# A change to a kernel

A Trainium2 kernel in raw Bass. Each change is traced through the code before it is run; then its result is given, and at the end why.

## The inputs

From the reference program:

~~~python
D_MODEL = 1024
BATCH = 1
SEQ = 256
DEPTH = 1
CHUNK = 64
N_META = 16
Q_BLOCK = 128
N_PAD = Q_BLOCK - N_META
PREFIX = N_PAD + N_META
MIX_WIDTH = D_MODEL
RET_HEADS = 4
RET_DV = (MIX_WIDTH // 2) // RET_HEADS
RET_DK = RET_DV // 2
FOX_HEADS = 8
FOX_DH = (MIX_WIDTH // 2) // FOX_HEADS
D_FF = 2816
CONV_W = 3
ROPE_BASE = 10000.0
EPS = 1e-6
NEG = -1e30
RET_QK = RET_HEADS * RET_DK
RET_V = RET_HEADS * RET_DV
FOX_W = FOX_HEADS * FOX_DH
SPLIT_POINTS = (RET_QK, 2 * RET_QK, 2 * RET_QK + RET_V, 2 * RET_QK + 2 * RET_V,
                2 * RET_QK + 2 * RET_V + FOX_W, 2 * RET_QK + 2 * RET_V + 2 * FOX_W,
                2 * RET_QK + 2 * RET_V + 3 * FOX_W)
IN_WIDTH = 2 * RET_QK + 2 * RET_V + 3 * FOX_W + FOX_HEADS
DEPTH_2 = 2
SB_HEADS = 8
SB_HEAD_DIM = 64
SB_WIDTH = SB_HEADS * SB_HEAD_DIM
CONV_CH = D_MODEL // 2
CONV_K = 31
NORM_EPS = 1e-6
LN_EPS = 1e-5
IN_SIZES = [SB_WIDTH, SB_WIDTH, SB_WIDTH, CONV_CH, CONV_CH, D_MODEL, D_MODEL]
def setup_inputs(seed=0):
    out = dict(first_inputs(seed))
    for name, value in second_inputs(seed + 1).items():
        if name != "x":
            out[name + "_2"] = value
    return out
def setup_inputs(seed=0):
    import zlib
    import numpy as np
    out = dict(_drawn_inputs(seed))
    spreads = {}
    factors = {'ret_norm_g': 5.411,
     'ffn_norm_g': 3.419,
     'conv_b': 5.02,
     'conv_b_2': 3.576,
     'conv_ln_b_2': 6.626}
    for name, (base, spread) in spreads.items():
        noise = np.random.default_rng([zlib.crc32(name.encode()), seed]).standard_normal(out[name].shape)
        drawn = base * np.exp(spread * noise) if base else spread * noise
        out[name] = __import__('jax').numpy.asarray(drawn.astype(out[name].dtype))
    for name, factor in factors.items():
        out[name] = (out[name] * factor).astype(out[name].dtype)
    return out
~~~

## The kernel

This version passes the check below. Parts that the changes do not touch are left out, as marked.

~~~python
from contextlib import ExitStack
import numpy as np
import concourse.bass as bass
from concourse import mybir
F32 = mybir.dt.float32
F32R = mybir.dt.float32r
ALU = mybir.AluOpType
ACT = mybir.ActivationFunctionType
P = 128
D = 1024
DC = D // P
SEQ, META = 256, 16
T = META + SEQ
# ... lines 14 to 16 left out
RET_H, RET_DK, RET_DV, CHUNK = 4, 64, 128, 64
FOX_H, FOX_DH = 8, 64
# ... lines 19 to 23 left out
G_LAST, G_FIRST_LAST = 2 + 3 * LAYERS, 3 + 3 * LAYERS
PAD = 112
EPS, LN_EPS, NEG, HIDDEN = 1e-6, 1e-5, -1e30, -2.0 ** 103
S8 = DC * P
# ... lines 28 to 48 left out
PRM_G = 0
# ... lines 50 to 55 left out
PRM_LNB = PRM_LNG + LAYERS * CC
PRM_N = PRM_LNB + LAYERS * CC
o = 0
SC1 = {}
for name, n in [("later", T), ("mask", FOX_MASK), ("dist", RETW), ("cos", T), ("sin", T), ("prob", 2 * FOX_W),
                ("probT", 2 * FOX_W), ("decay", 2 * RETW), ("qz", CC * P), ("wff", DC * FOX_H), ("wffg", DC * FOX_H),
                ("fbias", 1), ("lf", 3 * P), ("mx", 6), ("nmx", 4), ("rsum", 4), ("rinv", 4)]:
    SC1[name] = (o, n)
    o += n
# ... lines 65 to 70 stand in the diff
for name, n in [("kpad", CC * 384), ("u", CC * (CONV_K - 1 + T)), ("y", CC * T), ("keep", 2 * SBW),
                ("attn", 2 * SBW)]:
    SC2[name] = (o, n)
    o += n
# ... lines 75 to 100 left out
FOX_AT = [6, 8, 10, 12, 14]
# ... lines 102 to 104 left out
FV, FQ, FK, RQ, RK, RV, RG = 0, 4, 5, 12, 14, 16, 20
ROTQ, ROTK, RET_O, RET_DECAY, RET_SQ = 0, 2, 12, 4, 8
SPARE_SUM, SPARE_MASK = 8, 9
VV, QQ, GSB, GCV = 0, 4, 8, 16
def build(nc, hT, meta2, w8, w11, wff, fbias, prm_d, cst1_d, cst_d, outT):
    ctx = ExitStack()
    with ctx:
        def sb(name, shape, dt=F32):
            return ctx.enter_context(nc.sbuf_tensor(name, shape, dt))
        def sem(name):
            return ctx.enter_context(nc.semaphore(name))
        raw = sb("raw", [P, 4, S11])
        whi = sb("whi", [P, 4, S11], F32R)
        wlo = sb("wlo", [P, 4, S11], F32R)
        h = sb("h", [P, DC, T])
        xh = sb("xh", [P, DC, T], F32R)
        xl = sb("xl", [P, DC, T], F32R)
        ax = sb("ax", [P, FC, 2, T], F32R)
        ah, al = ax[:, :, 0, :], ax[:, :, 1, :]
        proj = sb("proj", [P, 24, T])
# ... lines 125 to 131 left out
        acc = sb("acc", [P, T])
        sq = sb("sq", [P, 2, T])
        rinv = sb("rinv", [P, T])
# ... lines 135 to 139 left out
        def s1(name):
            a, n = SC1[name]
            return scr[:, a:a + n]
# ... lines 143 to 145 left out
        later, fmask, dist, cos, sin = (s1(x) for x in ("later", "mask", "dist", "cos", "sin"))
        fmaskr = ax[:, SPARE_MASK:SPARE_MASK + 2, :, :].rearrange("p c s t -> p (c s t)")[:, 0:FOX_MASK]
        csumr = ax[0:P, SPARE_SUM, 0, :]
        prob, probT, decay_a = (s1(x).rearrange("p (b n) -> p b n", b=2) for x in ("prob", "probT", "decay"))
        prob_tail = s1("prob")[:, 0:T]
        qz = s1("qz").rearrange("p (c n) -> p c n", c=CC)
        decay_b = proj[:, RET_DECAY:RET_DECAY + 4, :].rearrange("p c t -> p (c t)")[:, 0:2 * RETW].rearrange("p (b n) -> p b n", b=2)
# ... lines 153 to 159 stand in the diff
        u = s2("u").rearrange("p (c n) -> p c n", c=CC)
        y = s2("y").rearrange("p (c n) -> p c n", c=CC)
        keep, attn = (s2(x).rearrange("p (b n) -> p b n", b=2) for x in ("keep", "attn"))
        gate = s2("gate").rearrange("p (b n) -> p b n", b=2)
# ... lines 164 to 167 left out
        W = [ctx.enter_context(nc.psum_tensor(f"W{i}", [P, 512], F32)) for i in range(4)]
        XP = ctx.enter_context(nc.psum_tensor("XP", [P, 2, 512], F32))
        XQ = ctx.enter_context(nc.psum_tensor("XQ", [P, 2, 512], F32))
        X = [XP[:, 0, :], XP[:, 1, :], XQ[:, 0, :], XQ[:, 1, :]]
        fox_out = XQ[:, :, FOX_W:]
        tail_out = XQ[:, 1, FOX_W:].rearrange("p (c h q) -> p c h q", c=CC, h=2)
        raw_landed = [sem(f"raw_landed{j}") for j in range(4)]
        hi_ready = [sem(f"hi_ready{j}") for j in range(4)]
        lo_ready = [sem(f"lo_ready{j}") for j in range(4)]
        mm_done = sem("mm_done")
        evac_done = sem("evac_done")
        xh_ready, xl_ready = sem("xh_ready"), sem("xl_ready")
        sq_ready, acc_done = sem("sq_ready"), sem("acc_done")
        acc_zero = sem("acc_zero")
        stat_mm, var_ready, sqrt_ready, r_ready = (sem(x) for x in ("stat_mm", "var_ready", "sqrt_ready", "r_ready"))
        conv_ready, act_ready = sem("conv_ready"), sem("act_ready")
        prod_ready, half_added = sem("prod_ready"), sem("half_added")
# ... lines 185 to 202 stand in the diff
        gain_step, gain_ready = sem("gain_step"), sem("gain_ready")
        fin_zero, fin_sq, fin_add, fin_mm, fin_var, fin_sqrt, fin_ready, fin_h = (
            sem(x) for x in ("fin_zero", "fin_sq", "fin_add", "fin_mm", "fin_var", "fin_sqrt", "fin_ready", "fin_h"))
        meta_sq, meta_sum, meta_h, meta_hi, meta_lo = (
            sem(x) for x in ("meta_sq", "meta_sum", "meta_h", "meta_hi", "meta_lo"))
        wo_half = sem("wo_half")
        glu_sig, u_ready, conv_step = (sem(x) for x in ("glu_sig", "u_ready", "conv_step"))
        v2_mm, v2_ready = sem("v2_mm"), sem("v2_ready")
        z_mm, soft_step, keep_ready, cum_mm, attn_ready, o_mm, o_hi, o_lo, hide_ready, tap_first = (
            sem(x) for x in ("z_mm", "soft_step", "keep_ready", "cum_mm", "attn_ready", "o_mm", "o_hi", "o_lo",
                             "hide_ready", "tap_first"))
        ln_step, ln_sum, ln_mm, ln_cent, ln_sq, ln_var, ln_sqrt, ln_rcp, ln_norm, ln_silu, s_hi, s_lo = (
            sem(x) for x in ("ln_step", "ln_sum", "ln_mm", "ln_cent", "ln_sq", "ln_var", "ln_sqrt", "ln_rcp", "ln_norm",
                             "ln_silu", "s_hi", "s_lo"))
        sig_ready, mix_ready, mix_hi, mix_lo = (
            sem(x) for x in ("sig_ready", "mix_ready", "mix_hi", "mix_lo"))
        out_ready, out_sent = sem("out_ready"), sem("out_sent")
# ... lines 220 to 229 left out
        def _(sp):
            def load(g, src, j, cols, first=False):
                if not first:
                    sp.wait_ge(hi_ready[j], g)
                    sp.wait_ge(lo_ready[j], g)
                sp.dma_start(raw[:, j, 0:cols], src).then_inc(raw_landed[j], 16)
            def slab8(n):
                return w8[bass.ds(n, 1), :, :].rearrange("a p c -> p (a c)")
            def slab11(n):
                return w11[bass.ds(n, 1), :, :].rearrange("a p c -> p (a c)")
            def loads(n, g, slab, first_slab, cols):
# ... lines 241 to 252 stand in the diff
            load(0, slab8(3), 3, S8, first=True)
            sp.dma_start(scr[:, 0:SC1_CONST], cst1_d).then_inc(c1_landed, 16)
            sp.dma_start(m2[:, :, :], meta2).then_inc(m2_landed, 16)
            sp.dma_start(prm[:, PRM_CW1:], prm_d[:, PRM_CW1:]).then_inc(taps_landed, 16)
            loads(N_QKV1 - 1, 1, slab8, W8_QKV1 + 4, S8)
            loads(N_WO, G_WO1, slab8, W8_WO1, S8)
            loads(N_UP, G_UP1, slab8, W8_UP1, S8)
            loads(N_DN, G_DN1, slab11, 0, S11)
            with sp.Fori(0, LAYERS) as l:
                g, n8, n11 = G_LAYER + PER_LAYER * l, W8_LAYER + W8_PER * l, W11_LAYER + W11_PER * l
                loads(N_UP, g + L_UPA, slab8, n8 + W8_UPA, S8)
# ... lines 264 to 271 left out
            for m in range(0, DC, 2):
                sp.wait_ge(out_ready, m + 2)
                sp.dma_start(outT[:, m:m + 2, :], h[:, m:m + 2, META:T]).then_inc(out_sent, 16)
            sp.wait_ge(out_sent, 16 * DC // 2)
        @block.gpsimd
        def _(pool):
            def lo(g, j, cols):
                pool.wait_ge(hi_ready[j], g + 1)
                pool.tensor_tensor(wlo[:, j, 0:cols], raw[:, j, 0:cols], whi[:, j, 0:cols].bitcast(F32),
                                   ALU.subtract).then_inc(lo_ready[j], 1)
            def los(n, g, kind):
                cols, slots = kind
                with pool.Fori(0, n) as i:
                    for j in slots:
                        lo(g + i, j, cols)
# ... lines 287 to 294 stand in the diff
            pool.tensor_copy(selr[:, :], ident[0:P, 0:FOX_H]).then_inc(sel_step, 1)
            pool.wait_ge(sel_step, 1)
            pool.tensor_copy(selr[FOX_LO, :], ident[FOX_LO, FOX_LO]).then_inc(sel_step, 1)
            pool.wait_ge(sel_step, 2)
            pool.tensor_copy(tailr[:, :].rearrange("p (h q) -> p h q", h=FOX_H),
                             selr[:, :].bitcast(F32).rearrange("p (h q) -> p h q", q=1).to_broadcast(
                                 [P, FOX_H, T - 2 * P])).then_inc(mask_ready, 1)
            pool.memset(qz[:, :, :], 0.0).then_inc(qz_zero, 1)
            pool.wait_ge(c1_landed, 16)
# ... lines 304 to 316 left out
        def _(act):
            def hi(g, j, cols, first=False):
                act.wait_ge(raw_landed[j], 16 * g + 16)
                if not first:
                    act.wait_ge(mm_done, 4 * g + j - 3)
                act.activation(whi[:, j, 0:cols], raw[:, j, 0:cols], ACT.Copy).then_inc(hi_ready[j], 1)
            def hi_ahead(g, j, own, nxt):
                dg, slot, cols, _ = ahead(j, own, nxt)
# ... lines 325 to 331 left out
            def square(p, m, b, t=0):
                act.activation(sq[:, b, t:], h[:, bass.ds(m, 1), t:], ACT.Square).then_inc(sq_ready, 1)
            def ffn_up(g, f, p, own, nxt, conv=False, t=0, fin=False):
                ta = T_A if conv else t
                def group(i, own, nxt, first=False):
                    for j in range(4):
# ... lines 338 to 342 left out
                        if j % 2 == 0 and conv:
                            act.wait_ge(evac_done, 4 * (g + i) + j + 1)
                            act.activation(actv[:, b, t:], gate[:, b, t:T], ACT.Identity,
                                           scale=prm[:, bass.ds(PRM_CW1 + CONV_W * c, 1)],
                                           bias=prm[:, bass.ds(PRM_CB1 + c, 1)]).then_inc(cv_first, 1)
# ... lines 348 to 416 left out
            def first_out_proj(g, p, t):
# ... lines 418 to 428 left out
                tail(5)
                hi_ahead(g + 1, 2, K8D, K8D)
                hi_ahead(g + 1, 3, K8D, K8D)
# ... lines 432 to 448 stand in the diff
                act.activation(vT[0:r, b, :], X[bank][0:r, :], ACT.Copy).then_inc(vt_ready, 1)
            def tail_query(c):
                act.wait_ge(evac_done, FQ + 2 * c + 1)
                act.wait_ge(qz_zero, 1)
                for half in range(2):
                    p0, q0, w = 64 * half, 2 * (T - 2 * P) * c + (T - 2 * P) * half, T - 2 * P
                    act.activation(qz[p0:p0 + 64, c, q0:q0 + w], proj[p0:p0 + 64, FQ + 2 * c, 2 * P:T],
                                   ACT.Copy).then_inc(qz_ready, 1)
# ... lines 457 to 466 left out
            def fox_probT(i):
                act.wait_ge(ft_mm, i + 1)
                if i == TAIL:
                    act.activation(probT[:, 0, :], X[2][:, 0:FOX_W], ACT.Copy).then_inc(ft_ready, 1)
                else:
                    act.activation(probT, XQ[:, :, 0:FOX_W], ACT.Copy).then_inc(ft_ready, 1)
            def fox_hi(i):
                act.wait_ge(fo_mm, i + 1)
                if i == TAIL:
                    for half in range(2):
                        p0 = 64 * half
                        act.activation(ah[p0:p0 + 64, CC:DC, 2 * P:T], tail_out[p0:p0 + 64, :, half, :],
                                       ACT.Copy).then_inc(fo_hi, 1)
                else:
                    act.activation(ah[:, CC + i, 0:2 * P].rearrange("p (b n) -> p b n", b=2), fox_out,
                                   ACT.Copy).then_inc(fo_hi, 1)
            def ret_decay(hd):
                if hd == 0:
                    act.wait_ge(c1_landed, 16)
# ... lines 486 to 489 left out
            def ret_vT(hd):
# ... lines 491 to 493 left out
                act.activation(vT2[:, hd, :], X[2][:, 0:3 * P], ACT.Copy).then_inc(rt_ready, 1)
            def ret_square(hd):
                act.wait_ge(ro_mm, hd + 1)
                act.activation(proj[:, RET_O + hd, :], X[3][:, 0:T], ACT.Copy).then_inc(ro_copy, 1)
# ... lines 498 to 504 stand in the diff
                if s == TURN_V + 1:
                    for b, bank in enumerate((0, 1, 3)):
                        values_on_tokens(b, bank)
                if RET_T < s <= RET_T + RET_H:
                    ret_vT(s - RET_T - 1)
                hi_ahead(s // 4, s % 4, K8A, K8A)
                if s == 2:
# ... lines 512 to 521 stand in the diff
                    tail_query(FOX_AT.index(s))
                if s - 4 in FOX_AT:
                    fox_hi(FOX_AT.index(s - 4))
                if s in (RET_S - 1, RET_S):
# ... lines 526 to 529 left out
                if RET_V < s <= RET_V + RET_H:
# ... lines 531 to 535 left out
            act.wait_ge(evac_done, 4 * N_QKV1)
            act.activation(proj[:, RG:RG + 4, :], proj[:, RG:RG + 4, :], ACT.Silu).then_inc(rg_ready, 1)
            hi_ahead(G_WO1, 1, K8D, K8D)
            for hd in range(RET_H):
                act.wait_ge(ro_ready, hd + 1)
                act.activation(ah[:, hd, :], proj[:, RET_O + hd, :], ACT.Copy).then_inc(ro_hi, 1)
# ... lines 542 to 546 left out
            def mixer(g, l, p, t):
                def first_tap(c):
                    act.wait_ge(u_ready, CC * l + c + 1)
                    act.activation(y[:, c, :], u[:, c, 0:T], ACT.Identity,
                                   scale=prm[:, PRM_CW2 + CC * CONV_K * l + CONV_K * c:PRM_CW2 + CC * CONV_K * l + CONV_K * c + 1],
                                   bias=prm[:, PRM_CB2 + CC * l + c:PRM_CB2 + CC * l + c + 1]).then_inc(tap_first, 1)
# ... lines 553 to 609 left out
                for c in range(CC):
                    act.wait_ge(ln_norm, CC * l + c + 1)
                    act.activation(y[:, c, :], y[:, c, :], ACT.Silu, scale=prm[:, PRM_LNG + CC * l + c:PRM_LNG + CC * l + c + 1],
                                   bias=prm[:, PRM_LNB + CC * l + c:PRM_LNB + CC * l + c + 1]).then_inc(ln_silu, 1)
# ... lines 614 to 640 left out
        def _(dve):
            def lo_ahead(g, j, own, nxt):
                dg, slot, cols, pools = ahead(j, own, nxt)
                if slot not in pools:
                    dve.wait_ge(hi_ready[slot], g + dg + 1)
                    dve.tensor_tensor(wlo[:, slot, 0:cols], raw[:, slot, 0:cols], whi[:, slot, 0:cols].bitcast(F32),
                                      ALU.subtract).then_inc(lo_ready[slot], 1)
            def norm_factor(p, t=0, fin=False):
                dve.wait_ge(stat_mm, p + 1)
                dve.tensor_scalar(rinv[:, t:], X[3][:, t:T], 1.0 / D, EPS * EPS if fin else EPS, ALU.mult,
                                  ALU.add).then_inc(var_ready, 1)
                if fin:
                    dve.wait_ge(fin_mm, 1)
                    dve.tensor_scalar(fin_r[:, T_B:], X[2][:, T_B:T], 1.0 / D, EPS, ALU.mult, ALU.add).then_inc(fin_var, 1)
                dve.wait_ge(sqrt_ready, p + 1)
                dve.reciprocal(rinv[:, t:], rinv[:, t:]).then_inc(r_ready, 1)
            def scaled(out, bank, n, t=0):
                dve.wait_ge(mm_done, n)
                return dve.tensor_tensor(out, W[bank][:, t:T], rinv[:, t:], ALU.mult)
            def take_lo(p, m, t=0):
                dve.wait_ge(xh_ready, split_base(p) + m + 1)
                dve.scalar_tensor_tensor(xl[:, bass.ds(m, 1), t:], h[:, bass.ds(m, 1), t:],
                                         prm[:, bass.ds(PRM_G + 8 * p + m, 1)],
                                         xh[:, bass.ds(m, 1), t:].bitcast(F32), ALU.mult, ALU.subtract).then_inc(xl_ready, 1)
            def add_square(p, m, b, t=0, first=False):
                dve.wait_ge(sq_ready, 8 * p + m + 1)
# ... lines 667 to 673 stand in the diff
                                         ALU.mult, ALU.add).then_inc(evac_done, slabs)
            def residual_halves(m, bank, n, coef, r):
                dve.wait_ge(mm_done, n)
                dve.scalar_tensor_tensor(h[:, bass.ds(m, 1), T_B:], W[bank][:, 0:T - T_B], coef, h[:, bass.ds(m, 1), T_B:],
                                         ALU.mult, ALU.add).then_inc(half_added, 1)
                dve.wait_ge(half_added, DC * r + m + 1)
                dve.scalar_tensor_tensor(h[:, bass.ds(m, 1), T_B:], W[bank][:, T - T_B:], coef, h[:, bass.ds(m, 1), T_B:],
                                         ALU.mult, ALU.add).then_inc(evac_done, 2)
            def residual_tail(p, m, b, n, t):
                dve.wait_ge(evac_done, n)
# ... lines 684 to 686 left out
            def clear_sum():
                dve.memset(acc[:, :], 0.0).then_inc(acc_zero, 1)
            def ffn_up(g, f, p, own, nxt, conv=False, t=0, fin=False):
                ta, tb = T_A if conv else t, t
                early = 2 if own[1] else 1
                def group(i, own, nxt, first=False):
                    for j in range(4):
# ... lines 694 to 697 left out
                        if j % 2 == 0:
                            scaled(gate[:, b, 2 + ta:T + 2], j, n, ta).then_inc(evac_done, 1)
# ... lines 700 to 757 left out
            def gains():
                last, first = (prm[:, PRM_G + DC * k:PRM_G + DC * k + DC] for k in (G_FIRST_LAST, 2))
# ... lines 760 to 808 left out
            def first_out_proj(g, p, t):
                def add(m):
# ... lines 811 to 830 left out
                add(5)
# ... lines 832 to 834 left out
                add(6)
                lo_ahead(g + 1, 2, K8D, K8D)
                tail(6)
                add(7)
                lo_ahead(g + 1, 3, K8D, K8D)
                tail(7)
# ... lines 841 to 860 stand in the diff
                return BLK[b][1] - BLK[b][0]
            def forget_gates():
# ... lines 863 to 874 stand in the diff
                for b in range(3):
                    both = X[2][0:rows(b), FOX_H * b:FOX_H * b + FOX_H].rearrange("p (r n) -> p r n", r=1)
                    dve.tensor_scalar(lf_s[0:rows(b), b, 0:5:4, :], both.to_broadcast([rows(b), 2, FOX_H]),
                                      -1.0 / FOX_DH ** -0.5, None, ALU.mult).then_inc(lf_ready, 1)
            def forget_parts():
                dve.wait_ge(c_mm, 1)
                dve.tensor_copy(csumr, X[2][0:P, 0:T]).then_inc(c_ready, 1)
                dve.wait_ge(c_ready, 1)
                dve.tensor_tensor(csumr[FOX_LO, :], X[2][FOX_LO, 0:T], csumr[FOX_LO, :].bitcast(F32),
                                  ALU.subtract).then_inc(c_ready, 1)
# ... lines 885 to 897 left out
            def fox_probs(i):
                dve.wait_ge(fl_exp, 4 * i + (1 if i == TAIL else 4))
                dve.reciprocal(rsinv, rsum).then_inc(fp_step, 1)
# ... lines 901 to 904 left out
                for b, cols in enumerate((FOX_A, FOX_B)):
                    w = P * (b + 1)
                    dve.tensor_tensor(prob[:, :, cols], prob[:, :, cols], rsinv[:, :, b:b + 1].to_broadcast([P, 2, w]),
                                      ALU.mult).then_inc(fp_ready, 1)
            def fox_lo(i):
                if i == TAIL:
                    for half in range(2):
                        p0 = 64 * half
                        dve.wait_ge(fo_hi, FOX_PAIRS + half + 1)
                        dve.tensor_tensor(al[p0:p0 + 64, CC:DC, 2 * P:T], tail_out[p0:p0 + 64, :, half, :],
                                          ah[p0:p0 + 64, CC:DC, 2 * P:T].bitcast(F32), ALU.subtract).then_inc(fo_lo, 1)
                    return
                dve.wait_ge(fo_hi, i + 1)
# ... lines 918 to 935 stand in the diff
                d, n = decays[i], RET_AT[2]
                for half in range(2):
                    dve.scalar_tensor_tensor(d[0:T - 2 * P, half, n:RETW], ret_last(half), RET_DK ** -0.5,
                                             d[0:T - 2 * P, half, n:RETW], ALU.mult, ALU.mult).then_inc(rs_ready, 1)
                dve.scalar_tensor_tensor(d[:, :, 0:n], XP[:, :, 0:n], RET_DK ** -0.5, d[:, :, 0:n], ALU.mult,
# ... lines 941 to 954 stand in the diff
                    dve.wait_ge(r_ready, 1)
                if s == TURN_V:
                    forget_tokens()
                if s == TURN_V + 1:
                    forget_parts()
                if s - 2 in FOX_AT:
                    fox_probs(FOX_AT.index(s - 2))
                if s - 1 in FOX_AT:
                    fox_max(FOX_AT.index(s - 1))
                if RET_S < s <= RET_S + 2:
# ... lines 965 to 971 stand in the diff
                    forget_logs()
                if s > RET_SUM:
# ... lines 974 to 994 stand in the diff
            ffn_down(G_DN1, 2, K8S, 1.0, T_B, two_norms=True)
            dve.wait_ge(zero_set, 2)
            def mixer(g, l, p, t):
                def taps(s):
                    for c, k, own, before in TAPS[s]:
# ... lines 1000 to 1004 left out
                        dve.scalar_tensor_tensor(y[:, c, :], u[:, c, k:k + T], w, y[:, c, :], ALU.mult,
                                                 ALU.add).then_inc(conv_step, 1)
                def keeps(c):
                    dve.wait_ge(soft_step, 3 * (CC * l + c) + 3)
                    dve.scalar_tensor_tensor(keep, XP[:, :, 0:SBW], 0.0, keep, ALU.max, ALU.add).then_inc(keep_ready, 1)
                def out_lo(c):
                    dve.wait_ge(o_hi, CC * l + c + 1)
                    dve.tensor_tensor(al[:, c, :], X[2][:, 0:T], ah[:, c, :].bitcast(F32), ALU.subtract).then_inc(o_lo, 1)
                ga = g + N_MIX
                for s in range(4 * N_MIX):
# ... lines 1015 to 1020 left out
                    if s == LN_FROM:
                        dve.wait_ge(conv_step, TAP_N * (l + 1))
                        dve.tensor_tensor(acc[:, :], y[:, 0, :], y[:, 1, :], ALU.add).then_inc(ln_step, 1)
# ... lines 1024 to 1122 left out
        def _(pe):
# ... lines 1124 to 1126 left out
            def slab(g, j, rhs, out, at=0, start=True, stop=True, each=None):
                pe.wait_ge(lo_ready[j], g + 1)
                for k, (mh, ml) in enumerate(rhs):
# ... lines 1130 to 1134 left out
                    ins = pe.matmul(out, wlo[:, j, w], mh, start=False, stop=stop and k == len(rhs) - 1,
                                    skip_group_check=True)
# ... lines 1137 to 1141 left out
            X_RHS = x_rhs()
# ... lines 1143 to 1145 left out
            def project(g, j, rhs, each=None, behind=3, t=0):
                emptied(4 * g + j - behind)
                slab(g, j, rhs, W[j][:, t:T], each=each).then_inc(mm_done, 1)
# ... lines 1149 to 1192 left out
            def ffn_down(g, f, t=0):
                def group(i, first=False):
                    for j in range(4):
# ... lines 1196 to 1198 left out
                        if t == T_B:
                            halves(g + i, j, f, half, j - half, first and j < 2).then_inc(mm_done, 1)
                            continue
                        slab(g + i, j, a_rhs(t)[half * HALF:(half + 1) * HALF], W[j - half][:, t:T], start=half == 0,
                             stop=half == 1, each=(al_ready, FC * f + half * HALF, 0) if first and j < 2 else None).then_inc(mm_done, 1)
                group(0, first=True)
                with pe.Fori(1, N_DN) as i:
                    group(i)
            def out_proj(g, rhs, ready, behind=(3, 3, 3, 3), t=0):
                first_pair(g, (rhs, rhs), ready, behind, t=(t, t))
                for n in range(2, 4 * N_WO):
                    project(g + n // 4, n % 4, rhs, behind=behind[n] if n < 4 else 3, t=t)
            def mm(out, lhsT, rhs, start):
                return pe.matmul(out, lhsT, rhs, start=start, stop=True, skip_group_check=True)
            def turn(out, c, src, b):
                a, e = BLK[b]
# ... lines 1215 to 1226 stand in the diff
                    ins = mm(X[2][0:e - a, FOX_H * b:FOX_H * b + FOX_H], ff_s[:, a:e], ident[0:FOX_H, 0:FOX_H], b == 0)
                ins.then_inc(lt_mm, 1)
            def forget_sums():
                pe.wait_ge(lf_ready, 3)
                pe.wait_ge(c1_landed, 16)
                for b, (a, e) in enumerate(BLK):
                    ins = mm(X[2][0:P, a:T], lf_s[0:e - a, b, :, :].rearrange("p r n -> p (r n)"),
                             later[0:e - a, 0:T - a], b == 0)
                ins.then_inc(c_mm, 1)
            def fox_logits(c):
                if c == 0:
                    pe.wait_ge(vt_ready, 3)
                    pe.wait_ge(c_ready, 2)
# ... lines 1240 to 1243 left out
                pe.wait_ge(evac_done, FK + 2 * c + 1)
# ... lines 1245 to 1289 left out
            def tail_values():
                pe.wait_ge(ft_ready, FOX_PAIRS + 1)
                w = 2 * (T - 2 * P)
                for c in range(CC):
                    for b in range(3):
                        r = BLK[b][1] - BLK[b][0]
                        ins = mm(X[3][:, FOX_W + w * c:FOX_W + w * c + w], vT[0:r, b, P * c:P * c + P],
                                 probT[0:r, 0, P * b + w * c:P * b + w * c + w], b == 0)
                ins.then_inc(fo_mm, 1)
            def ret_turn(hd):
                pe.wait_ge(evac_done, RV + hd + 1)
                if hd == 0:
                    pe.wait_ge(ft_ready, FOX_PAIRS + 1)
                else:
                    pe.wait_ge(rt_ready, hd)
                    pe.wait_ge(rs_ready, 3 if hd == 1 else 6)
                for b, (a, e) in enumerate(BLK):
# ... lines 1307 to 1313 stand in the diff
                    pe.wait_ge(rs_ready, 3)
                    pe.wait_ge(rt_ready, 1)
                for b in range(3):
                    a, e = BLK[b]
                    w = T - RET_FROM[b]
                    for part in range(2):
                        for half in range(2):
                            p0 = 32 * (2 * i + half)
                            out = X[half][0:e - a, RET_AT[b]:RET_AT[b] + w] if b < 2 else ret_last(half)
                            ins = mm(out, proj[p0:p0 + 32, ROTK + part, a:e], proj[p0:p0 + 32, ROTQ + part, RET_FROM[b]:T],
                                     b != 1 and part == 0)
                ins.then_inc(rs_mm, 1)
            def ret_values(hd):
# ... lines 1327 to 1333 left out
                for b in range(3):
                    r = BLK[b][1] - BLK[b][0]
                    ins = mm(X[3][:, RET_FROM[b]:T], vT2[0:r, hd, P * b:P * b + P],
                             decays[hd // 2][0:r, hd % 2, RET_AT[b]:RET_AT[b] + T - RET_FROM[b]], b == 0)
                ins.then_inc(ro_mm, 1)
            def ret_sums(hd):
                pe.wait_ge(ro_sq, hd + 1)
# ... lines 1341 to 1347 stand in the diff
                    mm(X[0][:, 0:T], vT[:, 0, 0:P], vT[:, 0, 0:T], True)
# ... lines 1349 to 1359 stand in the diff
                    forget_sums()
                    pe.wait_ge(evac_done, FV + CC)
                    for b, bank in enumerate((0, 1, 3)):
                        for c in range(CC):
                            ins = turn(X[bank], c, proj[:, FV + c, :], b)
                        ins.then_inc(vt_mm, 1)
                if s in FOX_AT[:FOX_PAIRS]:
                    fox_logits(FOX_AT.index(s))
                if s == FOX_AT[TAIL]:
# ... lines 1369 to 1391 left out
            for c in range(4):
                ins = slab(G_WO1, 2 + c // 2, ret, W[c][:, T_A:T], at=CC * (c % 2), start=False,
                           each=(ro_lo, 0, 0) if c == 0 else None)
# ... lines 1395 to 1500 left out
def branch_slabs(w):
    cols = chunk_cols(0, DC)
# ... lines 1503 to 1505 left out
def constants():
# ... lines 1507 to 1523 left out
    half = RET_DK // 2
# ... lines 1525 to 1527 left out
    first = np.concatenate([later, mask, dist, np.cos(ang), np.sin(ang)], 1)
    return first.astype(np.float32), every.astype(np.float32)
def kernel(**inputs):
# ... lines 1531 to 1538 left out
    cols = chunk_cols(0, DC)
# ... lines 1540 to 1544 left out
    for l in range(LAYERS):
        for f in ("ffn1", "ffn2"):
            up = [tiles(w, c) for c in chunk_cols(0, FC) for w in (a[f + "_w_gate_2"][l], a[f + "_w_up_2"][l])]
            if f == "ffn2":
                w = a["w_in_2"][l]
                cols = (interleaved(chunk_cols(1536, 4), chunk_cols(2048, 4)) + chunk_cols(1024, 4)
# ... lines 1551 to 1566 left out
    first, every = constants()
# ... lines 1568 to 1587 left out
~~~

## The check

Each version is built for the chip and then run in the instruction-level simulator with its race detector on. The run must end, and the outputs must be finite and agree with the reference within bounds. A version can fail by a data race, a semaphore race, a deadlock, NaN or inf, wrong values, a read of memory that it has not written, or a refusal by the build. The simulator fills memory that was never written with NaN and refuses most reads of bytes that still belong to an earlier tile. The race detector takes semaphore waits and drains, with what follows from them, as order. Queue order serves between TensorE's matmuls and transposes, except in the row-tile case below; on another engine it does not order a compute instruction's write after an earlier compute instruction's read, whatever the distance. It also counts as data races, when nothing orders them, two engines on one PSUM bank and 32-partition quadrant, reads included; two matmuls from different row tiles of one tiling mode into one bank and quadrant; and two Pool instructions in which different Q7 cores both read or both write the same 16 partitions, the cores being counted from each operand's start partition. A wait on an engine's compute instruction covers its earlier compute instructions. Most reads of SBUF or PSUM bytes last written under another tensor's name are refused, padding included.

## Change 1, to the kernel above

~~~diff
--- before.py
+++ after.py
@@ -65,6 +65,7 @@
 SC1_N = o
 SC1["ff"] = (SC1["decay"][0], T)
 SC1["fe"] = (SC1["decay"][0] + T, T)
+SC1["fm"] = (SC1["decay"][0] + 2 * T, T)
 SC1_CONST = SC1["prob"][0]
 o = 0
 SC2 = {}
@@ -153,7 +154,7 @@
         decays = [decay_a, decay_b]
         vT2 = vT[:, :, :].rearrange("p b n -> p (b n)").rearrange("p (h n) -> p h n", h=RET_H)
         wff_s, wffg = (s1(x).rearrange("p (k n) -> p k n", k=DC) for x in ("wff", "wffg"))
-        ff_s, fe_s, fb_s = (s1(x)[0:FOX_H, :] for x in ("ff", "fe", "fbias"))
+        ff_s, fe_s, fm_s, fb_s = (s1(x)[0:FOX_H, :] for x in ("ff", "fe", "fm", "fbias"))
         lf_s = s1("lf").rearrange("p (b r n) -> p b r n", b=3, r=P // FOX_H)
         mx, nmx, rsum, rsinv = (s1(x).rearrange("p (b n) -> p b n", b=2) for x in ("mx", "nmx", "rsum", "rinv"))
         kpad = s2("kpad").rearrange("p (c n) -> p c n", c=CC)
@@ -185,18 +186,20 @@
         ah_ready, al_ready = sem("ah_ready"), sem("al_ready")
         cv_first, cv_step = sem("cv_first"), sem("cv_step")
         zero_set, warm_set = sem("zero_set"), sem("warm_set")
+        half_landed = [sem(f"half_landed{j}") for j in range(2)]
+        hi_half, lo_half = sem("hi_half"), sem("lo_half")
         h_landed = [sem(f"h_landed{i}") for i in range(DC // 2)]
         prm_landed, taps_landed, cst_landed, c1_landed, m2_landed, ff_landed = (
             sem(x) for x in ("prm_landed", "taps_landed", "cst_landed", "c1_landed", "m2_landed", "ff_landed"))
-        wffg_ready, ff_mm, ff_step, ff_abs, ff_log, lt_mm, lf_ready, c_mm, c_ready = (
-            sem(x) for x in ("wffg_ready", "ff_mm", "ff_step", "ff_abs", "ff_log", "lt_mm", "lf_ready", "c_mm", "c_ready"))
+        wffg_ready, ff_mm, ff_step, ff_log, lt_mm, lf_ready, c_mm, c_ready = (
+            sem(x) for x in ("wffg_ready", "ff_mm", "ff_step", "ff_log", "lt_mm", "lf_ready", "c_mm", "c_ready"))
         vt_mm, vt_ready, rt_mm, rt_ready = (sem(x) for x in ("vt_mm", "vt_ready", "rt_mm", "rt_ready"))
         mask_ready, sel_step, qz_zero, qz_ready, lf_zero = (
             sem(x) for x in ("mask_ready", "sel_step", "qz_zero", "qz_ready", "lf_zero"))
         fl_mm, fl_max, fl_exp, fp_step, fp_ready, ft_mm, ft_ready, fo_mm, fo_hi, fo_lo, fl_step = (
             sem(x) for x in ("fl_mm", "fl_max", "fl_exp", "fp_step", "fp_ready", "ft_mm", "ft_ready", "fo_mm",
                              "fo_hi", "fo_lo", "fl_step"))
-        rot_step, rot_ready = sem("rot_step"), sem("rot_ready")
+        rot_scale, rot_step, rot_ready = sem("rot_scale"), sem("rot_step"), sem("rot_ready")
         rs_mm, rd_ready, rs_ready, ro_mm, ro_copy, ro_sq, rv_mm, rvar_ready, rsqrt_ready, rn_step, rg_ready, ro_ready, ro_hi, ro_lo = (
             sem(x) for x in ("rs_mm", "rd_ready", "rs_ready", "ro_mm", "ro_copy", "ro_sq", "rv_mm", "rvar_ready",
                              "rsqrt_ready", "rn_step", "rg_ready", "ro_ready", "ro_hi", "ro_lo"))
@@ -241,12 +244,21 @@
                 with sp.Fori(0, n) as i:
                     for j in range(4):
                         load(g + i, slab(first_slab + 4 * i + j), j, cols)
-            load(0, slab8(0), 0, S8, first=True)
+            def load_half(j, half):
+                cols = slice(half * S8 // 2, (half + 1) * S8 // 2)
+                sp.dma_start(raw[:, j, cols], slab8(j)[:, cols]).then_inc(raw_landed[j] if half else half_landed[j], 16)
+            def load_h(i):
+                sp.dma_start(h[:, 2 * i:2 * i + 2, :], hT[:, 2 * i:2 * i + 2, :]).then_inc(h_landed[i], 16)
+            load_half(0, 0)
             sp.dma_start(prm[:, 0:PRM_CW1], prm_d[:, 0:PRM_CW1]).then_inc(prm_landed, 16)
-            for i in range(DC // 2):
-                sp.dma_start(h[:, 2 * i:2 * i + 2, :], hT[:, 2 * i:2 * i + 2, :]).then_inc(h_landed[i], 16)
-            load(0, slab8(1), 1, S8, first=True)
+            load_h(0)
+            load_half(0, 1)
+            load_h(1)
             sp.dma_start(wff_s, wff).then_inc(ff_landed, 16)
+            load_h(2)
+            load_h(3)
+            load_half(1, 0)
+            load_half(1, 1)
             sp.dma_start(fb_s, fbias).then_inc(ff_landed, 16)
             load(0, slab8(2), 2, S8, first=True)
             sp.dma_start(cst[:, :], cst_d).then_inc(cst_landed, 16)
@@ -287,8 +299,7 @@
             def first_los(g):
                 for j in SHARED:
                     lo(g, j, S8)
-            for j in range(2, 4):
-                lo(0, j, S8)
+            lo(0, 3, S8)
             pool.wait_ge(cst_landed, 16)
             pool.tensor_copy(identr[:, :], ident).then_inc(hide_ready, 1)
             pool.tensor_copy(hider[:, :], hide).then_inc(hide_ready, 1)
@@ -432,17 +443,28 @@
                 tail(6)
                 tail(7)
             act.preload_act_table_set("sqrt_and_others")
-            hi(0, 0, S8, first=True)
+            def hi_part(j, half):
+                cols = slice(half * S8 // 2, (half + 1) * S8 // 2)
+                if half:
+                    act.wait_ge(raw_landed[j], 16)
+                else:
+                    act.wait_ge(half_landed[j], 16)
+                act.activation(whi[:, j, cols], raw[:, j, cols], ACT.Copy).then_inc(hi_ready[j] if half else hi_half, 1)
+            hi_part(0, 0)
             act.wait_ge(prm_landed, 16)
             for m in range(DC):
+                if m == 2:
+                    hi_part(0, 1)
                 act.wait_ge(h_landed[m // 2], 16)
                 split_x(0, m)
-            for j in (1, 2):
-                hi(0, j, S8, first=True)
+            hi_part(1, 0)
+            hi_part(1, 1)
+            hi(0, 2, S8, first=True)
+            act.wait_ge(mm_done, 1)
             for m in range(DC):
                 if m >= 2:
                     act.wait_ge(acc_done, m - 1)
-                square(0, m, m % 2)
+                act.activation(X[m % 2][:, 0:T], h[:, m, :], ACT.Square).then_inc(sq_ready, 1)
             def values_on_tokens(b, bank):
                 act.wait_ge(vt_mm, b + 1)
                 r = BLK[b][1] - BLK[b][0]
@@ -498,7 +520,7 @@
                 act.activation(proj[:, RET_SQ + hd, :], X[3][:, 0:T], ACT.Square).then_inc(ro_sq, 1)
             def ret_sqrt(hd):
                 act.wait_ge(rvar_ready, hd + 1)
-                act.activation(proj[:, RET_SQ + hd, :], proj[:, RET_SQ + hd, :], ACT.Sqrt).then_inc(rsqrt_ready, 1)
+                act.activation(X[hd % 2][:, 0:T], X[hd % 2][:, 0:T], ACT.Sqrt).then_inc(rsqrt_ready, 1)
             for s in range(4 * N_QKV1):
                 if s - 3 in FOX_AT:
                     fox_probT(FOX_AT.index(s - 3))
@@ -512,10 +534,12 @@
                     sqrt_stat(0)
                     act.preload_act_table_set("natural_log_exp_and_others")
                 if s == 3:
-                    act.wait_ge(ff_abs, 1)
+                    act.wait_ge(ff_step, 1)
+                    act.activation(fe_s, ff_s, ACT.Abs, bias=fb_s).then_inc(ff_log, 1)
+                    act.wait_ge(ff_log, 1)
                     act.activation(fe_s, fe_s, ACT.Exp, scale=-1.0).then_inc(ff_log, 1)
-                    act.wait_ge(ff_log, 1)
-                    act.activation(fe_s, fe_s, ACT.Ln, bias=1.0).then_inc(ff_log, 1)
+                    act.wait_ge(ff_log, 2)
+                    act.activation(X[3][0:FOX_H, 0:T], fe_s, ACT.Ln, bias=1.0).then_inc(ff_log, 1)
                 if s - 1 in FOX_AT:
                     fox_exp(FOX_AT.index(s - 1))
                 if s in FOX_AT[:FOX_PAIRS]:
@@ -667,7 +691,8 @@
                 dve.wait_ge(acc_zero, p + 1)
                 if not first:
                     dve.wait_ge(acc_done, 8 * p + m)
-                dve.tensor_tensor(acc[:, t:], acc[:, t:], sq[:, b, t:], ALU.add).then_inc(acc_done, 1)
+                src = X[b][:, 0:T] if isinstance(p, int) and p == 0 else sq[:, b, t:]
+                dve.tensor_tensor(acc[:, t:], acc[:, t:], src, ALU.add).then_inc(acc_done, 1)
             def residual(p, m, bank, n, slabs, coef, t):
                 dve.wait_ge(mm_done, n)
                 dve.scalar_tensor_tensor(h[:, bass.ds(m, 1), t:], W[bank][:, t:T], coef, h[:, bass.ds(m, 1), t:],
@@ -841,20 +866,30 @@
             dve.memset(vT[:, 0, :], 0.0).then_inc(warm_set, 1)
             clear_sum()
             dve.memset(s1("lf"), 0.0).then_inc(lf_zero, 1)
-            def first_lo(j):
-                dve.wait_ge(hi_ready[j], 1)
-                dve.tensor_tensor(wlo[:, j, 0:S8], raw[:, j, 0:S8], whi[:, j, 0:S8].bitcast(F32),
-                                  ALU.subtract).then_inc(lo_ready[j], 1)
-            first_lo(0)
+            def lo_part(j, half):
+                cols = slice(half * S8 // 2, (half + 1) * S8 // 2)
+                if half:
+                    dve.wait_ge(hi_ready[j], 1)
+                else:
+                    dve.wait_ge(hi_half, j + 1)
+                dve.tensor_tensor(wlo[:, j, cols], raw[:, j, cols], whi[:, j, cols].bitcast(F32),
+                                  ALU.subtract).then_inc(lo_ready[j] if half else lo_half, 1)
+            lo_part(0, 0)
             dve.wait_ge(prm_landed, 16)
             for m in range(DC):
+                if m == 2:
+                    lo_part(0, 1)
                 dve.wait_ge(h_landed[m // 2], 16)
                 take_lo(0, m)
-            first_lo(1)
             dve.wait_ge(ff_landed, 32)
             dve.tensor_tensor(wffg[:, :, :], wff_s[:, :, :],
                               prm[:, PRM_G:PRM_G + DC].rearrange("p (k n) -> p k n", n=1).to_broadcast([P, DC, FOX_H]),
                               ALU.mult).then_inc(wffg_ready, 1)
+            lo_part(1, 0)
+            lo_part(1, 1)
+            dve.wait_ge(hi_ready[2], 1)
+            dve.tensor_tensor(wlo[:, 2, 0:S8], raw[:, 2, 0:S8], whi[:, 2, 0:S8].bitcast(F32),
+                              ALU.subtract).then_inc(lo_ready[2], 1)
             for m in range(DC):
                 add_square(0, m, m % 2, first=m == 0)
             def rows(b):
@@ -863,12 +898,11 @@
                 dve.wait_ge(ff_mm, 1)
                 dve.tensor_tensor(ff_s, X[2][0:FOX_H, 0:T], rinv[0:FOX_H, :], ALU.mult).then_inc(ff_step, 1)
                 dve.wait_ge(ff_step, 1)
-                dve.tensor_scalar(ff_s, ff_s, fb_s, None, ALU.add).then_inc(ff_step, 1)
+                dve.tensor_scalar(fm_s, ff_s, fb_s, 0.0, ALU.add, ALU.min).then_inc(ff_step, 1)
+            def forget_logs():
+                dve.wait_ge(ff_log, 3)
                 dve.wait_ge(ff_step, 2)
-                dve.scalar_tensor_tensor(fe_s, ff_s, -1.0, ff_s, ALU.mult, ALU.max).then_inc(ff_abs, 1)
-            def forget_logs():
-                dve.wait_ge(ff_log, 2)
-                dve.scalar_tensor_tensor(ff_s, ff_s, 0.0, fe_s, ALU.min, ALU.subtract).then_inc(ff_step, 1)
+                dve.tensor_tensor(ff_s, fm_s, X[3][0:FOX_H, 0:T], ALU.subtract).then_inc(ff_step, 1)
             def forget_tokens():
                 dve.wait_ge(lt_mm, 1)
                 dve.wait_ge(lf_zero, 1)
@@ -918,18 +952,23 @@
                 dve.tensor_tensor(al[:, CC + i, 0:2 * P].rearrange("p (b n) -> p b n", b=2), fox_out,
                                   ah[:, CC + i, 0:2 * P].bitcast(F32).rearrange("p (b n) -> p b n", b=2),
                                   ALU.subtract).then_inc(fo_lo, 1)
-            def rotary(k, src, dst):
-                x1, x2 = proj[:, src, :], proj[:, src + 1, :]
-                t1, t2 = acc[:, :], sq[:, 0, :]
-                n = 4 * k
-                for a, b, op, out in ((cos, sin, ALU.subtract, dst), (sin, cos, ALU.add, dst + 1)):
-                    if n:
-                        dve.wait_ge(rot_ready, n // 2)
-                    dve.tensor_tensor(t1, x1, a, ALU.mult).then_inc(rot_step, 1)
-                    dve.tensor_tensor(t2, x2, b, ALU.mult).then_inc(rot_step, 1)
-                    n += 2
+            def rotary_scales():
+                dve.wait_ge(c1_landed, 16)
+                dve.tensor_tensor(sq[:, 0, :], cos, rinv[:, :], ALU.mult).then_inc(rot_scale, 1)
+                dve.tensor_tensor(sq[:, 1, :], sin, rinv[:, :], ALU.mult).then_inc(rot_scale, 1)
+            def rotary(k, s, dst):
+                a, part = W[s % 4][:, 0:T], proj[:, s, :]
+                by_cos, by_sin = sq[:, 0, :], sq[:, 1, :]
+                dve.wait_ge(mm_done, s + 1)
+                dve.wait_ge(rot_scale, 2)
+                dve.tensor_tensor(part, a, by_sin, ALU.mult).then_inc(rot_step, 1)
+                dve.tensor_tensor(a, a, by_cos, ALU.mult).then_inc(rot_step, 1)
+                if s % 2:
+                    n, w = 4 * k + 4, W[s % 4 - 1][:, 0:T]
+                    dve.wait_ge(rot_step, n - 1)
+                    dve.tensor_tensor(proj[:, dst, :], w, part, ALU.subtract).then_inc(rot_ready, 1)
                     dve.wait_ge(rot_step, n)
-                    dve.tensor_tensor(proj[:, out, :], t1, t2, op).then_inc(rot_ready, 1)
+                    dve.tensor_tensor(proj[:, dst + 1, :], a, proj[:, s - 1, :], ALU.add).then_inc(evac_done, 2)
             def ret_weights(i):
                 dve.wait_ge(rs_mm, i + 1)
                 dve.wait_ge(rd_ready, 2 * i + 2)
@@ -941,14 +980,14 @@
                                          ALU.mult).then_inc(rs_ready, 1)
             def ret_var(hd):
                 dve.wait_ge(rv_mm, hd + 1)
-                dve.tensor_scalar(proj[:, RET_SQ + hd, :], X[hd % 2][:, 0:T], 1.0 / RET_DV, EPS, ALU.mult,
+                dve.tensor_scalar(X[hd % 2][:, 0:T], X[hd % 2][:, 0:T], 1.0 / RET_DV, EPS, ALU.mult,
                                   ALU.add).then_inc(rvar_ready, 1)
             def ret_norm(hd):
                 dve.wait_ge(rsqrt_ready, hd + 1)
-                dve.reciprocal(proj[:, RET_SQ + hd, :], proj[:, RET_SQ + hd, :]).then_inc(rn_step, 1)
+                dve.reciprocal(X[hd % 2][:, 0:T], X[hd % 2][:, 0:T]).then_inc(rn_step, 1)
                 dve.wait_ge(rn_step, 2 * hd + 1)
                 dve.scalar_tensor_tensor(proj[:, RET_O + hd, :], proj[:, RET_O + hd, :], prm[:, PRM_RETG + hd:PRM_RETG + hd + 1],
-                                         proj[:, RET_SQ + hd, :], ALU.mult, ALU.mult).then_inc(rn_step, 1)
+                                         X[hd % 2][:, 0:T], ALU.mult, ALU.mult).then_inc(rn_step, 1)
             for s in range(4 * N_QKV1):
                 if s == 0:
                     norm_factor(0)
@@ -965,7 +1004,12 @@
                     ret_weights(s - RET_S - 1)
                 if s > RET_SUM:
                     ret_var(s - RET_SUM - 1)
-                scaled(proj[:, s, :], s % 4, s + 1).then_inc(evac_done, 1)
+                if RQ <= s < RV:
+                    rotary((s - RQ) // 2, s, ROTQ if s < RK else ROTK)
+                else:
+                    scaled(proj[:, s, :], s % 4, s + 1).then_inc(evac_done, 1)
+                if s == FOX_AT[0] + 3:
+                    rotary_scales()
                 if s == 2:
                     forget_gates()
                 if s == 3:
@@ -974,21 +1018,21 @@
                     ret_norm(s - RET_SUM - 1)
                 if s - 4 in FOX_AT:
                     fox_lo(FOX_AT.index(s - 4))
-                if s == RQ + 1:
-                    dve.wait_ge(evac_done, RQ + 2)
-                    rotary(0, RQ, ROTQ)
-                if s == RK + 1:
-                    dve.wait_ge(evac_done, RK + 2)
-                    rotary(1, RK, ROTK)
-            dve.wait_ge(rg_ready, 1)
-            for hd in range(RET_H):
+            def ret_gate(hd):
                 dve.wait_ge(rn_step, 2 * hd + 2)
                 dve.tensor_tensor(proj[:, RET_O + hd, :], proj[:, RET_O + hd, :], proj[:, RG + hd, :],
                                   ALU.mult).then_inc(ro_ready, 1)
-            for hd in range(RET_H):
+            def ret_lo(hd):
                 dve.wait_ge(ro_hi, hd + 1)
                 dve.tensor_tensor(al[:, hd, :], proj[:, RET_O + hd, :], ah[:, hd, :].bitcast(F32),
                                   ALU.subtract).then_inc(ro_lo, 1)
+            dve.wait_ge(rg_ready, 1)
+            ret_gate(0)
+            ret_gate(1)
+            for hd in range(RET_H):
+                ret_lo(hd)
+                if hd + 2 < RET_H:
+                    ret_gate(hd + 2)
             first_out_proj(G_WO1, 1, T_A)
             dve.wait_ge(taps_landed, 16)
             ffn_up(G_UP1, 0, 1, K8D, K11, conv=True, t=T_B)
@@ -1215,12 +1259,38 @@
                 if b < 2:
                     return pe.transpose(out[:, P * c:P * c + P], src[:, a:e], ident)
                 return mm(out[0:16, P * c:P * c + P], src[:, a:e], ident, c == 0)
-            def forget_logits():
+            def forget_logits(k):
                 pe.wait_ge(wffg_ready, 1)
+                pe.wait_ge(h_landed[k // 2], 16)
+                return mm(X[2][0:FOX_H, 0:T], wffg[:, k, :], h[:, k, :], k == 0)
+            def first_slab():
+                out = W[0][:, 0:T]
                 for k in range(DC):
-                    pe.wait_ge(h_landed[k // 2], 16)
-                    ins = mm(X[2][0:FOX_H, 0:T], wffg[:, k, :], h[:, k, :], k == 0)
-                ins.then_inc(ff_mm, 1)
+                    if k == 0:
+                        pe.wait_ge(lo_half, 1)
+                    if k == DC // 2:
+                        pe.wait_ge(lo_ready[0], 1)
+                    pe.wait_ge(xl_ready, k + 1)
+                    w = slice(k * P, k * P + P)
+                    pe.matmul(out, whi[:, 0, w], xh[:, k, :], start=k == 0, stop=False, skip_group_check=True)
+                    pe.matmul(out, whi[:, 0, w], xl[:, k, :], start=False, stop=False, skip_group_check=True)
+                    ins = pe.matmul(out, wlo[:, 0, w], xh[:, k, :], start=False, stop=k == DC - 1, skip_group_check=True)
+                    if k >= DC // 2:
+                        if k == DC - 1:
+                            ins.then_inc(mm_done, 1)
+                        forget_logits(k - DC // 2)
+            def second_slab():
+                for half in range(2):
+                    if half:
+                        pe.wait_ge(lo_ready[1], 1)
+                    else:
+                        pe.wait_ge(lo_half, 2)
+                    for k in range(half * DC // 2, (half + 1) * DC // 2):
+                        w = slice(k * P, k * P + P)
+                        pe.matmul(W[1][:, 0:T], whi[:, 1, w], xh[:, k, :], start=k == 0, stop=False, skip_group_check=True)
+                        pe.matmul(W[1][:, 0:T], whi[:, 1, w], xl[:, k, :], start=False, stop=False, skip_group_check=True)
+                        ins = pe.matmul(W[1][:, 0:T], wlo[:, 1, w], xh[:, k, :], start=False, stop=k == DC - 1, skip_group_check=True)
+                ins.then_inc(mm_done, 1)
             def forget_turn():
                 pe.wait_ge(ff_step, 3)
                 for b, (a, e) in enumerate(BLK):
@@ -1307,7 +1377,8 @@
                     ins = pe.transpose(X[2][0:e - a, P * b:P * b + P], proj[:, RV + hd, a:e], ident)
                 ins.then_inc(rt_mm, 1)
             def ret_scores(i):
-                pe.wait_ge(rot_ready, 4)
+                pe.wait_ge(rot_ready, 2)
+                pe.wait_ge(evac_done, RV)
                 if i == 0:
                     pe.wait_ge(fl_exp, 4 * FOX_PAIRS + 1)
                 else:
@@ -1341,7 +1412,7 @@
                 if hd < 2:
                     pe.wait_ge(rs_ready, 6)
                 else:
-                    pe.wait_ge(rvar_ready, hd - 1)
+                    pe.wait_ge(rn_step, 2 * hd - 2)
                 mm(X[hd % 2][:, 0:T], ones, proj[:, RET_SQ + hd, :], True).then_inc(rv_mm, 1)
             def keep_warm(n):
                 for _ in range(n):
@@ -1349,11 +1420,19 @@
             pe.wait_ge(warm_set, 1)
             keep_warm(WARM_UP)
             for s in range(4 * N_QKV1):
-                project(s // 4, s % 4, X_RHS, each=(xl_ready, 0, 0) if s == 0 else None)
+                if s == 0:
+                    first_slab()
+                elif s == 1:
+                    second_slab()
+                else:
+                    project(s // 4, s % 4, X_RHS)
                 if s == FORGET:
+                    forget_logits(4)
+                    forget_logits(5)
                     pe.wait_ge(cst_landed, 16)
                     stat(0)
-                    forget_logits()
+                    forget_logits(6)
+                    forget_logits(7).then_inc(ff_mm, 1)
                 if s == TURN_V - 1:
                     forget_turn()
                 if s == TURN_V:
~~~

### Trace

1. The diff, in order.
- `SC1["fm"]`: a T-column alias at decay + 2T. `fm_s` is its rows 0:8.
- New semaphores `half_landed`, `hi_half`, `lo_half`, `rot_scale`. `ff_abs` is removed.
- sp: slabs 0 and 1 load in halves, and `h` is interleaved with them.
- Pool: `lo(0, 2)` is removed and DVE takes it.
- ACT: `hi_part`; first squares go to X[0]/X[1]; `ret_sqrt` works in PSUM; Abs moves from DVE; Ln writes X[3].
- DVE: `add_square` reads X for p = 0; `lo_part`; forget-gate chain; `rotary_scales`; `rotary` on W banks in place; `ret_var`/`ret_norm` in X[hd % 2]; gate and lo interleaved.
- PE: `first_slab`, `second_slab`, `forget_logits(k)`; new waits in `ret_scores` and `ret_sums`.

2. Space for `fm`. The alias ends at decay + 3T = decay + 816 and decay has 2*RETW columns. RETW's line is left out, so the bound cannot be formed exactly. A causal layout of 272 + 144 + 16 columns would give 864. If the alias did run over it would stay inside `scr`, on `qz`. No finding is drawn.

3. Halved loads. `load_half(0, 0)` gives `half_landed[0]` 16, and the second half gives `raw_landed[0]` 16. ACT waits on each separately. `hi_half` goes 1 (slab 0), 2 (slab 1); DVE waits `hi_half` j + 1. `lo_half` goes 1, 2, and PE waits 1 and 2. The refill of raw slot 0 waits `hi_ready[0]` and `lo_ready[0]` at 1, set by second halves whose engine's earlier work is covered. This closes.

4. Does startup deadlock? PE at k = 4 runs `forget_logits(0)`, which waits `wffg_ready`. DVE sets it after its eight `take_lo` calls and `ff_landed` 32. Both those loads are issued by sp with no wait on PE. ACT waits `mm_done` 1 only after `hi(0, 2)`, and `mm_done` 1 comes at k = 7. DVE's `lo_part(1, ...)` needs only ACT work ahead of that wait. No cycle.

5. Squares in PSUM. `keep_warm` writes X[0] on PE, and ACT's first write comes after `act.wait_ge(mm_done, 1)`, which covers it. For m = 2 ACT waits `acc_done` 1, so the add that read X[0] is finished; for m = 7 it waits 6, the read of X[1] by m = 5. X[0] and X[1] are separate 2 KiB banks. This closes.

6. The forget gate. X[2] receives k = 0..3 inside `first_slab` and 4..7 at `FORGET`, with start only at k = 0. W[0]'s group is another bank. DVE writes `ff_s` (`ff_step` 1) and `fm_s` (2). ACT waits `ff_step` 1, runs Abs, Exp and Ln with `ff_log` 1, 2 between them. DVE rewrites `ff_s` after `ff_log` 3. X[3]'s earlier reader is `norm_factor`, which precedes `ff_step` 1. The value is min(x, 0) − ln(1 + exp(−|x|)), as before. The subtraction has one PSUM input, within the Trainium skill's VectorE rule on its PSUM page. This closes.

7. `rotary_scales` at s = 6 + 3 = 9: waits `c1_landed`; `rinv` follows `dve.wait_ge(r_ready, 1)`. It writes `sq[:, 0]` and `sq[:, 1]`; first use is at s = 12 behind `rot_scale` 2. ACT's later squares of the next norm follow `evac_done` 24. Closes.

8. `rotary` by hand. At s = 12, `a` = W[0][:, 0:T] and `part` = proj[:, 12, :]. DVE waits `mm_done` 13 and `rot_scale` 2, then issues two instructions back to back:
`dve.tensor_tensor(part, a, by_sin, ALU.mult).then_inc(rot_step, 1)`
`dve.tensor_tensor(a, a, by_cos, ALU.mult).then_inc(rot_step, 1)`
The first reads all 272 columns of W[0]. The second overwrites the same 272 columns. Is there an order between that read and that write? The only waits on `rot_step` are inside `if s % 2:`, and at s = 12 that branch is skipped. At s = 13 they follow both products. The waits on `mm_done` and `rot_scale` stand before both instructions.

9. Could queue order serve? Both are on DVE, and the check takes queue order only between TensorE instructions; on another engine it does not order a write after an earlier read. The Trainium skill, on VectorE, likewise says that the DRAIN after an op is not a visibility fence, and measures same-engine hazards that need a semaphore. The second instruction's own elementwise read and write are one instruction, so its in-place form is not the issue; the separate earlier reader is. The removed `rotary` waited `rot_ready` before overwriting its temporaries, a wait that goes with the removed lines and has no counterpart here. The pair races at s = 12, 13, 14 and 15, on W[0], W[1], W[2], W[3].

10. The rest of `rotary`. At s = 13, k = 0, n = 4: `rot_step` 3 covers the new `part`, and proj[0] = x1 cos − x2 sin. `rot_step` 4 covers `a`, and proj[1] = x2 cos + x1 sin. `evac_done` goes from 12 to 14. PE's s = 15 project needs evac 12, and s = 16 needs 13. No deadlock. `ret_scores` waits `rot_ready` 2 and `evac_done` 16, which covers both outputs of both pairs.

11. Retention norm. `ret_var` writes X[hd % 2] after `rv_mm`, ACT takes the root after `rvar_ready`, DVE reciprocates after `rsqrt_ready`, then waits `rn_step` 2hd + 1. PE reuses X[0] for hd = 2 after `rn_step` 2, which is norm 0 finished. DVE produces it at step RET_SUM + 1, before needing PE's hd = 2. Only one PSUM operand enters the last product. Closes.

12. The tail. `ret_gate(0)`, `ret_gate(1)`, then each `ret_lo(hd)` ahead of `ret_gate(hd + 2)`. ACT's copy of head hd waits `ro_ready` hd + 1, and gate 2 needs only `rn_step` 6. No cycle.

13. Weighing. Startup, forget gate and norm close on printed waits. The in-place product on W[s % 4] overwrites bytes that the DVE instruction just before it reads, and no wait stands between them. This holds on every schedule and is first met at s = 12. Values could well come out right on an in-order datapath, so the forecast is a reported data race rather than wrong numbers.

Verdict before the run: it fails with a data race (chance of passing: 6 in 100).

### Result

The version passed the check. It also gave the right result on a Trainium2 chip.

## Why change 1 passed

A near version failed with a semaphore race:

~~~text
SemaphoreRace: SP (I-60) increments semaphore 133:half_landed from 16 to 32 and is not ordered after Activation (I-824)'s wait for it >= 16, which can be met by SP (I-52) (incremented it to 16) and also by this update: on hardware the wait may pass after either.
~~~

From that version to this one:

~~~diff
--- before.py
+++ after.py
@@ -187,5 +187,6 @@
         cv_first, cv_step = sem("cv_first"), sem("cv_step")
         zero_set, warm_set = sem("zero_set"), sem("warm_set")
-        half_landed, hi_half, lo_half = sem("half_landed"), sem("hi_half"), sem("lo_half")
+        half_landed = [sem(f"half_landed{j}") for j in range(2)]
+        hi_half, lo_half = sem("hi_half"), sem("lo_half")
         h_landed = [sem(f"h_landed{i}") for i in range(DC // 2)]
         prm_landed, taps_landed, cst_landed, c1_landed, m2_landed, ff_landed = (
@@ -246,5 +247,5 @@
             def load_half(j, half):
                 cols = slice(half * S8 // 2, (half + 1) * S8 // 2)
-                sp.dma_start(raw[:, j, cols], slab8(j)[:, cols]).then_inc(raw_landed[j] if half else half_landed, 16)
+                sp.dma_start(raw[:, j, cols], slab8(j)[:, cols]).then_inc(raw_landed[j] if half else half_landed[j], 16)
             def load_h(i):
                 sp.dma_start(h[:, 2 * i:2 * i + 2, :], hT[:, 2 * i:2 * i + 2, :]).then_inc(h_landed[i], 16)
@@ -448,5 +449,5 @@
                     act.wait_ge(raw_landed[j], 16)
                 else:
-                    act.wait_ge(half_landed, 16 * j + 16)
+                    act.wait_ge(half_landed[j], 16)
                 act.activation(whi[:, j, cols], raw[:, j, cols], ACT.Copy).then_inc(hi_ready[j] if half else hi_half, 1)
             hi_part(0, 0)
~~~

The run's evidence bears on the halved loads. `sp` issues `load_half(0, 0)` and later `load_half(1, 0)`, with no wait on ACT between them, so both DMAs can be in flight.

In the near version both incremented one `half_landed`, and ACT waited for `16 * j + 16`. The message names that: SP I-60 takes it from 16 to 32, unordered after Activation I-824's wait for 16, which either update may meet. The Trainium skill's DMA page gives the hazard: completion is spread over up to 16 engines, so one DMA's early increments can fill another's count and release a reader of bytes that have not landed.

Here `half_landed[j]` gets one DMA only, so 16 means that the first half of slab j is there. `raw_landed[j]` for the second half is likewise per slot. `hi_half` and `lo_half` can stay shared: each is counted by one compute engine, whose later increment comes after its earlier one.

The pair in `rotary` that reads and then overwrites `W[s % 4]` was not reported, and the chip's result was right. Nothing printed says why the detector did not report it; likely it is because the in-place instruction reads the same bytes itself.

The trace in hindsight. Steps 9 and 13 went wrong; the facts that step 8 lists hold. Steps 9 and 13 took `dve.tensor_tensor(a, a, by_cos, ALU.mult)` after `dve.tensor_tensor(part, a, by_sin, ALU.mult)` as a certain race. It is true that no wait stands between them, and the check's sentence on a write after an earlier read, taken literally, predicts a report; the run disagrees. What was assumed is that the sentence covers an overwriting instruction which also reads the same bytes on the same engine. The printed code does not settle that, so certainty on every schedule was too much.

Step 9 also leaned on the Trainium skill, whose measured same-engine hazards are reads after writes, while this pair is a write after a read.

Step 3 closed the halved loads correctly, but passed over the decisive point, that the two first halves are unordered DMAs which ACT awaits separately, and so must not share a semaphore. `load_half` and the sp order showed it. The counts in steps 4, 5, 10, 11 and 12 hold.

To carry over. When a load is split into several DMAs, check that DMAs which can be in flight together do not share a semaphore whose intermediate value is awaited. An unwaited in-place overwrite behind a read on the same VectorE queue was not reported here, so it should not be forecast as certain.
